# A change to a kernel

A Trainium2 kernel in raw Bass. Each change is traced through the code before it is run; then its result is given, and at the end why.

## The inputs

From the reference program:

~~~python
D_MODEL = 1024
BATCH = 1
SEQ = 256
DEPTH = 2
MIX_WIDTH = D_MODEL
ATTN_HEADS = 8
HEAD_DIM = 64
ATTN_WIDTH = ATTN_HEADS * HEAD_DIM
DILATED_PATTERNS = ((128, 1), (512, 4), (2048, 16))
QUERY_BLOCK = 128
ROPE_THETA = 500000.0
ROPE_DIM = HEAD_DIM // 4
POOL_WINDOWS = (2, 4, 8, 16)
POOL_GROUPS = len(POOL_WINDOWS)
POOL_WIDTH = MIX_WIDTH - ATTN_WIDTH
POOL_GROUP_DIM = POOL_WIDTH // POOL_GROUPS
AB_IN_WIDTH = 3 * ATTN_WIDTH + POOL_WIDTH
SGU_CHUNK = 128
SGU_GROUPS = 8
SGU_WIDTH = MIX_WIDTH
SGU_GROUP_DIM = SGU_WIDTH // SGU_GROUPS
PEER_HEADS = 8
PEER_N_KEYS = 128
PEER_EXPERTS = PEER_N_KEYS * PEER_N_KEYS
PEER_TOPK = 16
PEER_QUERY_DIM = 256
PEER_HALF_DIM = PEER_QUERY_DIM // 2
PEER_TOKEN_BLOCK = 512
N_EVEN = (DEPTH + 1) // 2
N_ODD = DEPTH // 2
RMS_EPS = 1e-6
NEG_INF = -1e30
kernel_name = "hybrid_dilated_pool_sgu_peer_encoder"
_drawn_inputs = setup_inputs
def setup_inputs(seed: int = 0) -> dict:
    key = jax.random.key(seed)
    ks = jax.random.split(key, 20)
    f32 = jnp.float32
    def nrm(k, shape, scale):
        return jax.random.normal(k, shape, f32) * scale
    return {
        "x": nrm(ks[0], (BATCH, SEQ, D_MODEL), 1.0),
        "norm_mix": 1.0 + nrm(ks[1], (DEPTH, D_MODEL), 0.02),
        "norm_ffn": 1.0 + nrm(ks[2], (DEPTH, D_MODEL), 0.02),
        "norm_final": 1.0 + nrm(ks[3], (D_MODEL,), 0.02),
        "ab_w_in": nrm(ks[4], (N_EVEN, D_MODEL, AB_IN_WIDTH), D_MODEL ** -0.5),
        "ab_w_out": nrm(ks[5], (N_EVEN, MIX_WIDTH, D_MODEL), MIX_WIDTH ** -0.5),
        "pool_w": nrm(ks[6], (N_EVEN, POOL_GROUPS, POOL_GROUP_DIM, POOL_GROUP_DIM), POOL_GROUP_DIM ** -0.5),
        "pool_scale": 1.0 + nrm(ks[7], (N_EVEN, POOL_WIDTH), 0.02),
        "c_w_in": nrm(ks[8], (N_ODD, D_MODEL, 2 * SGU_WIDTH), D_MODEL ** -0.5),
        "c_norm": 1.0 + nrm(ks[9], (N_ODD, SGU_WIDTH), 0.02),
        "c_w_s": nrm(ks[10], (N_ODD, SGU_GROUPS, SGU_CHUNK, SGU_CHUNK), SGU_CHUNK ** -0.5),
        "c_b_s": 1.0 + nrm(ks[11], (N_ODD, SGU_GROUPS, SGU_CHUNK), 0.02),
        "c_w_out": nrm(ks[12], (N_ODD, SGU_WIDTH, D_MODEL), SGU_WIDTH ** -0.5),
        "peer_w_q": nrm(ks[13], (DEPTH, D_MODEL, PEER_HEADS * PEER_QUERY_DIM), D_MODEL ** -0.5),
        "peer_sub_keys": nrm(ks[14], (DEPTH, PEER_HEADS, 2, PEER_N_KEYS, PEER_HALF_DIM), PEER_HALF_DIM ** -0.5),
        "peer_w_down": nrm(ks[15], (DEPTH, PEER_EXPERTS, D_MODEL), D_MODEL ** -0.5),
        "peer_w_up": nrm(ks[16], (DEPTH, PEER_EXPERTS, D_MODEL), PEER_HEADS ** -0.5),
    }
def setup_inputs(seed=0):
    import zlib
    import numpy as np
    out = dict(_drawn_inputs(seed))
    spreads = {}
    factors = {}
    for name, (base, spread) in spreads.items():
        noise = np.random.default_rng([zlib.crc32(name.encode()), seed]).standard_normal(out[name].shape)
        drawn = base * np.exp(spread * noise) if base else spread * noise
        out[name] = __import__('jax').numpy.asarray(drawn.astype(out[name].dtype))
    for name, factor in factors.items():
        out[name] = (out[name] * factor).astype(out[name].dtype)
    return out
~~~

## The kernel

This version passes the check below. Parts that the changes do not touch are left out, as marked.

~~~python
from contextlib import ExitStack
import numpy as np
import concourse.bass as bass
from concourse import mybir
F32 = mybir.dt.float32
F32R = mybir.dt.float32r
I32 = mybir.dt.int32
U32 = mybir.dt.uint32
ALU = mybir.AluOpType
ACT = mybir.ActivationFunctionType
AX = mybir.AxisListType
P = 128
LAYERS = 2
SEQ = 256
TILES = SEQ // P
DM = 1024
DC = DM // P
PROJ = 2048
NB = PROJ // 512
EPS = 1e-6
HALF = DM // 2
QUARTERS = 4
HEADS = 8
HD = 64
ROT = HD // 8
WINDOWS = (2, 4, 8, 16)
PATTERNS = ((128, 1), (512, 4), (2048, 16))
GROUPS = 8
RH = 8
HALVES = 2 * RH
KEYS = 128
TOPK = 16
SEGS = ((0, 1, 16), (1, 2, 8), (2, 4, 5), (4, 8, 3), (8, 16, 1))
CAND = sum((a1 - a0) * nb for a0, a1, nb in SEGS)
LOWEST = -3.0e38
BLOCKS = KEYS
RAW = 4
WHI = 4
WLO = 2
TOK = 4
SPARSE = 64
DENSE = SEQ - SPARSE
PICKS = RH * TOPK // 2
EXPERTS = KEYS * KEYS
RING = 6
OPERAND = 2 * DENSE
TGROUPS = DENSE // TOK
IN_BLOCKS, OUT_BLOCKS, Q_BLOCKS = 16, 8, 16
MIX_BLOCKS = IN_BLOCKS + OUT_BLOCKS + Q_BLOCKS
Q_FROM = IN_BLOCKS + OUT_BLOCKS
UP_FROM = MIX_BLOCKS + BLOCKS
LAYER = UP_FROM + BLOCKS
SPLIT = MIX_BLOCKS + BLOCKS
EXP_AT = (18, 48)
IDS_AT = 60
TAKE_AT = 27
G_FROM = 64
DOWN_BANKS = (0, 1, 4)
SLOTS = len(DOWN_BANKS)
G_TO = G_FROM + TGROUPS
ONES_FROM, ONES = 8, 432
EARLY = 20
def dots_after(b):
    return EARLY + max(0, min(PICKS - EARLY, (b - G_FROM - 1) * (PICKS - EARLY) // 60))
def axpys_after(b):
    return max(0, min(PICKS, (b - 7) * PICKS // 112))
TURN_QK, SCORE_BEFORE = 11, (12, 14)
MIX_BEFORE = 14
SUBK_AT = 0
WS_AT = 2048
CN_AT = 3072
BS_AT = 4096
POOLM_AT = 4608
POOLED_AT = 6656
POOLW_AT = 7680
LN_AT = 8192
ROT_AT = 8704
QT_AT = 9216
PROJ_AT = 16384
QKT_AT = 20480
VN_AT = 20480
PR_AT = 22528
PT_AT = 26624
HN_AT = 30720
GF_AT = 13312
RING_AT = BLOCKS * DENSE
SC_AT = (RING_AT, 20800)
EQ_AT = SC_AT[1] + HALVES * KEYS
CD_AT = EQ_AT + 24 * CAND
HT_AT = RING_AT + RING * DM
SMALL_FREE_AT = 24
GF_FREE_AT = 80
# ... lines 93 to 95 left out
ONES_PIECES = -(-(SC_AT[1] - G_FROM * DENSE) // ONES)
assert ONES_FROM + RAW + ONES_PIECES < IDS_AT
IDX_AT, GATE_AT, HID_AT, COEF_AT = 768, 832, 896, 960
BEST_AT, CIF_AT, IDF_AT, CI_AT = 1024, 1280, 1536, 1792
def build_trunk(nc, x_d, gam_d, gfin_d, tab_d, ident_d, iota_d, lncount_d, poolm_d, poolw_d,
                pscale_d, wm_d, ws_d, bs_d, cnorm_d, subk_d, wd_d, wu_d, gff_d, sel_d, rows_d, out_d):
    ctx = ExitStack()
    with ctx:
        def sb(name, shape, dt):
            return ctx.enter_context(nc.sbuf_tensor(name, shape, dt))
        def sem(name):
            return ctx.enter_context(nc.semaphore(name))
        arena = sb("arena", [P, BLOCKS * SEQ], F32)
        xs = sb("xs", [P, TILES, DM], F32)
# ... lines 110 to 118 left out
        gam = sb("gam", [P, 2 * LAYERS, DC], F32)
# ... lines 120 to 125 left out
        rinv = sb("rinv", [P, 3, TILES], F32)
# ... lines 127 to 132 left out
        ps = ctx.enter_context(nc.psum_tensor("ps", [P, 8, 512], F32))
        def at(start, *dims):
            size = int(np.prod(dims))
            v = arena[:, start:start + size]
            if len(dims) == 1:
                return v
            names = "abcd"[:len(dims)]
            return v.rearrange(f"p ({' '.join(names)}) -> p {' '.join(names)}",
                               **{k: d for k, d in zip(names, dims)})
        H = at(0, BLOCKS, DENSE)
# ... lines 143 to 155 left out
        hn = at(HN_AT, TILES, DM)
        qT = at(QT_AT, HALVES, SEQ)
        subk = at(SUBK_AT, HALVES, KEYS)
        scores = [at(SC_AT[t], HALVES * KEYS) for t in range(TILES)]
# ... lines 160 to 187 left out
        def pair(v):
            return v.rearrange("p (s t i) -> p s t i", s=2, t=TOK)
# ... lines 190 to 193 left out
        def down_psum(s):
            return ps[:, DOWN_BANKS[s], 0:DENSE]
        numbers, places = ps[:, 7, 0:P], iota[:, 0:CAND]
        numbers3 = numbers.unsqueeze(1).to_broadcast([P, TOK, P])
        first_sv = ps[:, 5, 0:P].rearrange("p (h k) -> p h k", h=RH)
        first_id = ps[:, 5, P:2 * P].rearrange("p (h k) -> p h k", h=RH)
        found = at(EQ_AT, 24, CAND)
        def block_of(b):
            return arena[:, bass.ds(b * DENSE, DENSE)]
        x_loaded = [sem(f"x_loaded{k}") for k in range(2)]
        consts_loaded, tabs_loaded = sem("consts_loaded"), sem("tabs_loaded")
        subk_loaded = sem("subk_loaded")
        sgu_loaded, gfin_loaded = sem("sgu_loaded"), sem("gfin_loaded")
        raw_full = [sem(f"raw_full{s}") for s in range(RAW)]
        out_stored = sem("out_stored")
        sumsq_done, total_done, std_done, rinv_done = (
            sem("sumsq_done"), sem("total_done"), sem("std_done"), sem("rinv_done"))
        hn_done, hT_psum = sem("hn_done"), sem("hT_psum")
        hh_done, hl_done = sem("hh_done"), sem("hl_done")
        tile_summed, x_ready = sem("tile_summed"), sem("x_ready")
        prime_done = sem("prime_done")
        scaled_pool, scaled_act = sem("scaled_pool"), sem("scaled_act")
        proj_sb = sem("proj_sb")
        pool_psum, pooled_sb, poolmix_psum = sem("pool_psum"), sem("pooled_sb"), sem("poolmix_psum")
        rot_done, qkT_psum, qkT_sb = sem("rot_done"), sem("qkT_psum"), sem("qkT_sb")
        s_psum, nmax_done, exp_done, p_done = sem("s_psum"), sem("nmax_done"), sem("exp_done"), sem("p_done")
        pT_psum, pT_sb, pv_psum = sem("pT_psum"), sem("pT_sb"), sem("pv_psum")
        vn_done, sgu_psum, gated_done = sem("vn_done"), sem("sgu_psum"), sem("gated_done")
        gT_psum = sem("gT_psum")
        q_summed, qT_sb, sc_psum, sc_sb = sem("q_summed"), sem("qT_sb"), sem("sc_psum"), sem("sc_sb")
        best_done, gexp_done, idg_done, idg_psum = (
            sem("best_done"), sem("gexp_done"), sem("idg_done"), sem("idg_psum"))
        whi_done, wlo_pool, wlo_dve, w_used = sem("whi_done"), sem("wlo_pool"), sem("wlo_dve"), sem("w_used")
# ... lines 227 to 234 left out
        hT_done = sem("hT_done")
# ... lines 236 to 239 left out
        def blocks(eng, body, first, last):
            with eng.Fori(first // RAW, last // RAW) as i:
                for j in range(RAW):
                    body(i * RAW + j, j)
        block = ctx.enter_context(nc.Block())
        @block.sync
        def _(sp):
            for l in range(LAYERS):
                def load(src, row, used, count, s):
                    sp.wait_ge(used, count)
                    sp.dma_start(raw[:, s, :], src[l, bass.ds(row, 1)].rearrange("b p n -> p (b n)")
                                 ).then_inc(raw_full[s], 16)
                for s in range(RAW):
                    if l:
                        sp.wait_ge(wlo_dve, l * BLOCKS - RAW + 1 + s)
                    if l == 0 and s in (0, 2):
                        k = s // 2
                        ks = slice(k * HALF, (k + 1) * HALF)
                        sp.dma_start(xs[:, :, ks], x_d[:, :, ks]).then_inc(x_loaded[k], 16)
                        if k == 0:
                            sp.dma_start(ident[:, :], ident_d).then_inc(consts_loaded, 16)
                            sp.dma_start(gam[:, :, :], gam_d).then_inc(consts_loaded, 16)
                    sp.dma_start(raw[:, s, :], wm_d[l, s]).then_inc(raw_full[s], 16)
                if l == 0:
# ... lines 264 to 272 left out
                def load_mix(b, s):
                    load(wm_d, b, wlo_pool, l * MIX_BLOCKS + b - RAW + 1, s)
# ... lines 275 to 291 left out
                def load_up(b, s):
                    load(wu_d, b, wlo_dve, l * BLOCKS + b - RAW + 1, s)
# ... lines 294 to 297 left out
            for i in range(QUARTERS):
# ... lines 299 to 302 left out
                else:
                    sp.wait_ge(hn_done, QUARTERS * LAYERS + k + 1)
                sp.dma_start(out_d[:, t, ks], hn[:, t, ks]).then_inc(out_stored, 16)
            sp.wait_ge(out_stored, 16 * QUARTERS)
        @block.gpsimd
        def _(pool):
            for l in range(LAYERS):
                def low_part(b, s, first=False):
                    n = b + l * LAYER
                    pool.wait_ge(whi_done, b + 1 + l * SPLIT)
                    if not first:
                        pool.wait_ge(w_used, n - WLO + 1)
                    nc.gpsimd.tensor_tensor(w_lo[:, s % WLO, :], raw[:, s, :],
                                            whs[:, s].bitcast(F32), ALU.subtract).then_inc(wlo_pool, 1)
                def gather(q):
                    n = q + l * 2 * PICKS
                    s = n % RING
                    if n >= RING:
                        pool.wait_ge(row_used, n - RING + 1)
                    table = rows_d if q < PICKS else wu_d.rearrange("l b p n -> (l b p) n")
                    nc.gpsimd.indirect_dma_start(
                        ring[:, s, :], None, table,
                        bass.IndirectOffsetOnAxis(ap=row_index[:, q % PICKS:q % PICKS + 1], axis=0)
                    ).then_inc(row_full[s], 16)
# ... lines 327 to 342 left out
        def _(act):
            norms, primes = [0], [0]
            def prime(func):
                if primes[0]:
                    act.wait_ge(prime_done, primes[0])
                nc.scalar.activation(primed[:, :], ident[:, 0:1], func).then_inc(prime_done, 1)
                primes[0] += 1
            def norm_stats(src, junk, ready, base, order=range(TILES)):
                norms[0] += 1
                for i in range(QUARTERS):
                    t, k = order[i // 2], i % 2
                    ks = slice(k * HALF, (k + 1) * HALF)
                    if ready is not None:
                        act.wait_ge(ready, base + i + 1)
                    nc.scalar.activation(junk[:, t, ks], src[:, t, ks], ACT.Square,
                                         accum_out=sumsq[:, k, t:t + 1]).then_inc(sumsq_done, 1)
                act.wait_ge(total_done, norms[0])
                nc.scalar.activation(std[:, :], total[:, :], ACT.Sqrt).then_inc(std_done, 1)
            def high_part(n, s, first=False):
                act.wait_ge(raw_full[s], (n - s) * (16 // RAW) + 16)
                if not first:
                    act.wait_ge(w_used, n - WHI + 1)
                nc.scalar.activation(whs[:, s], raw[:, s, :], ACT.Copy).then_inc(whi_done, 1)
            def high_parts(first, last):
                blocks(act, high_part, first, last)
            def split_chunks(ready, base, bank, scale, chunks=range(DC)):
                for c in chunks:
                    act.wait_ge(ready, base + c // 2 + 1)
                    src = ps[:, bank + c // 2, c % 2 * SEQ:(c % 2 + 1) * SEQ]
                    nc.scalar.activation(hh[:, c, :], src, ACT.Copy, scale=scale(c)).then_inc(hh_done, 1)
            high_part(0, 0, first=True)
            act.wait_ge(consts_loaded, 32)
            for l in range(LAYERS):
# ... lines 376 to 382 left out
                def high(b):
                    high_part(b + l * LAYER, b % RAW)
# ... lines 385 to 389 left out
                def take_projection(f):
                    act.wait_ge(rinv_done, in_norm)
                    for i in range(QUARTERS):
                        t, k = divmod(i, 2)
# ... lines 394 to 398 left out
                        if l == 0:
                            o = f * DM + k * 512
                            nc.scalar.activation(proj[:, t, o:o + 512], src, ACT.Copy,
                                                 scale=rinv[:, 0, t:t + 1]).then_inc(proj_sb, 1)
                        else:
                            dst = (u_sb if f else v_sb)[:, t, k * 512:(k + 1) * 512]
                            nc.scalar.activation(dst, src, ACT.Gelu_apprx_tanh,
                                                 scale=rinv[:, 0, t:t + 1]).then_inc(proj_sb, 1)
                for b in range(6, 12):
                    high(b)
                if l == 0:
                    def exponents(h):
                        act.wait_ge(nmax_done, h + 1)
                        for t in range(TILES):
                            p = probs[:, h, t * SEQ:(t + 1) * SEQ]
                            nc.scalar.activation(p, p, ACT.Exp, bias=rowmax[:, h, t:t + 1],
                                                 accum_out=rowsum[:, h, t:t + 1]).then_inc(exp_done, 1)
                    def take_probsT(h):
                        act.wait_ge(pT_psum, h + 1)
                        nc.scalar.activation(probsT[:, h, :], ps[:, h % 4, :], ACT.Copy).then_inc(pT_sb, 1)
                    take_projection(0)
                    prime(ACT.Exp)
# ... lines 421 to 429 left out
                    for g in range(len(WINDOWS)):
                        act.wait_ge(pool_psum, g + 1)
                        nc.scalar.activation(pooledT[:, g, :], ps[:, 4 + g, 0:SEQ],
                                             ACT.Copy).then_inc(pooled_sb, 1)
                    exponents(5)
                    take_probsT(0)
                    for g in range(len(WINDOWS)):
                        act.wait_ge(poolmix_psum, g + 1)
                        nc.scalar.activation(hh[:, 4 + g, :], ps[:, 4 + g, SEQ:2 * SEQ], ACT.Copy,
                                             scale=pscale[:, g:g + 1]).then_inc(hh_done, 1)
                    take_probsT(1)
                    exponents(6)
# ... lines 442 to 453 left out
                    for j in range(HEADS // 2):
                        act.wait_ge(pv_psum, j + 1)
                        nc.scalar.activation(hh[:, j, :], ps[:, j, 0:SEQ], ACT.Copy).then_inc(hh_done, 1)
                else:
                    prime(ACT.Gelu_apprx_tanh)
                    take_projection(0)
                    high(12)
                    prime(ACT.Sqrt)
                    norm_stats(v_sb, vn, proj_sb, 8 * l)
                    for b in range(13, 16):
                        high(b)
                    prime(ACT.Gelu_apprx_tanh)
                    for b in range(16, 19):
                        high(b)
                    take_projection(1)
                    high(19)
                    split_chunks(gT_psum, 0, near, lambda c: 1.0)
                    for b in range(20, Q_FROM):
                        high(b)
                prime(ACT.Sqrt)
                for b in range(Q_FROM, Q_FROM + 3):
                    high(b)
                norm_stats(xs, hn, x_ready, 8 * l)
                high(Q_FROM + 3)
                split_chunks(hT_psum, 8 * l + 4, 4, lambda c: gam[:, 2 * l + 1, c:c + 1])
                def take_queries(f):
                    for i in range(4 * f, 4 * f + 4):
                        if i % 4 < 3:
                            act.wait_ge(q_summed, 6 * l + 3 * f + i % 4 + 1)
                        else:
                            act.wait_ge(w_used, l * LAYER + Q_FROM + (f + 1) * DC)
                        nc.scalar.activation(qT[:, 2 * i:2 * i + 2, :],
                                             ps[:, i, :].rearrange("p (c t) -> p c t", t=SEQ),
                                             ACT.Copy).then_inc(qT_sb, 1)
                act.wait_ge(hng_done, l + 1)
                act.wait_ge(hl_done, 3 * DC * (l + 1))
                for b in range(Q_FROM + 4, Q_FROM + 12):
                    high(b)
                    if b < Q_FROM + 8:
                        for c in (2 * (b - Q_FROM - 4), 2 * (b - Q_FROM - 4) + 1):
                            o = c % 2 * SEQ + SPARSE
                            nc.scalar.activation(hT[:, c, :], ps[:, 4 + c // 2, o:o + DENSE], ACT.Copy,
                                                 scale=gam[:, 2 * l + 1, c:c + 1]).then_inc(hT_done, 1)
                take_queries(0)
                high_parts(l * LAYER + Q_FROM + 12, l * LAYER + MIX_BLOCKS)
                take_queries(1)
                for i in range(8):
                    act.wait_ge(sc_psum, 8 * l + i + 1)
                    nc.scalar.activation(scores[i // 4][:, i % 4 * 512:(i % 4 + 1) * 512],
                                         ps[:, i, :], ACT.Copy).then_inc(sc_sb, 1)
                def take_hidden(b):
                    act.wait_ge(w_used, b + 1 + l * LAYER + MIX_BLOCKS)
                    nc.scalar.activation(block_of(b), down_psum(b % SLOTS), ACT.Gelu_apprx_tanh).then_inc(h_done, 1)
                def activate_hidden(b):
                    act.wait_ge(w_used, b + 1 + l * LAYER + MIX_BLOCKS)
                    part = down_psum(b % SLOTS)
                    nc.scalar.activation(part, part, ACT.Gelu_apprx_tanh).then_inc(h_psum, 1)
                def write_ones(i):
                    if i == 0:
                        act.wait_ge(h_rows_psum, l + 1)
                    first = G_FROM * DENSE + i * ONES
                    size = min(first + ONES, SC_AT[1]) - first
                    nc.scalar.activation(arena[:, first:first + size],
                                         ident[:, 0:1].to_broadcast([P, size]), ACT.Copy, scale=0.0,
                                         bias=1.0).then_inc(ones_done, 1)
                def take_picks():
                    act.wait_ge(idg_done, TILES * l + 1)
                    for half in range(2):
                        here, picks = slice(half * SPARSE, (half + 1) * SPARSE), slice(half * PICKS, (half + 1) * PICKS)
                        nc.scalar.activation(row_index[here], idf[0:SPARSE, 0, picks], ACT.Copy,
                                             bias=float(l * EXPERTS)).then_inc(picks_taken, 1)
                        nc.scalar.activation(row_gate[here], bb[0:SPARSE, picks], ACT.Copy).then_inc(picks_taken, 1)
                def scale_first(g):
                    act.wait_ge(oh1_equal, g + 1 + l * TGROUPS)
                    for k in range(TOK):
                        t = SPARSE + g * TOK + k
                        nc.scalar.activation(oh1g[:, g % 2, k, :], oh1g[:, g % 2, k, :], ACT.Copy,
                                             scale=gT[:, t:t + 1]).then_inc(oh1_done, 1)
                bb = ret[:, BEST_AT:BEST_AT + TILES * P]
                prime(ACT.Gelu_apprx_tanh)
                take_hidden(0)
                take_hidden(1)
                for b in range(RAW, BLOCKS):
# ... lines 537 to 546 left out
                    if b == IDS_AT:
                        act.wait_ge(idg_done, TILES * (l + 1))
                        late = BLOCKS * DENSE - SC_AT[1]
                        nc.scalar.activation(arena[:, SC_AT[1]:BLOCKS * DENSE], ident[:, 0:1].to_broadcast([P, late]),
                                             ACT.Copy, scale=0.0, bias=1.0).then_inc(ones_done, 1)
                    if G_FROM <= b < G_TO:
                        scale_first(b - G_FROM)
                def round_hidden(b, s):
                    nc.scalar.activation(parts[:, s, :, 0], block_of(b), ACT.Copy).then_inc(ghhi_done, 1)
                def up(b, s):
                    high_part(b + l * LAYER + UP_FROM, s)
                    round_hidden(b, s)
# ... lines 559 to 577 left out
                for k in range(2):
                    nc.scalar.activation(joined[:, k * HALF:(k + 1) * HALF], ps[:, 4 + k, :],
                                         ACT.Copy).then_inc(tile_out, 1)
                if l + 1 < LAYERS:
                    high_parts((l + 1) * LAYER, (l + 1) * LAYER + RAW)
            prime(ACT.Sqrt)
            norm_stats(xs, vn, x_ready, 8 * LAYERS - 4, order=(1, 0))
            act.wait_ge(rinv_done, norms[0])
            for k in range(2):
                part = hn[:, 0, k * HALF:(k + 1) * HALF]
                act.wait_ge(scaled_pool, k + 1)
                nc.scalar.activation(part, part, ACT.Copy, scale=rinv[:, 0, 0:1]).then_inc(scaled_act, 1)
        @block.tensor
        def _(pe):
            def mm(out, lhsT, rhs, start=True, stop=True, shared=False):
                return nc.tensor.matmul(out, lhsT, rhs, start=start, stop=stop, skip_group_check=shared)
            def transpose_tokens(src, bank, done, pairs=range(DC // 2)):
                for i in pairs:
                    for c in (2 * i, 2 * i + 1):
                        for t in range(TILES):
                            o = (c % 2) * SEQ + t * P
                            last = nc.tensor.transpose(ps[:, bank + i, o:o + P],
                                                       src[:, t, c * P:(c + 1) * P], ident[:, :])
                    last.then_inc(done, 1)
            def high_ready(b, l):
                pe.wait_ge(whi_done, (b if b < MIX_BLOCKS else b - BLOCKS) + 1 + l * SPLIT)
            def low_ready(b, l):
                pe.wait_ge(wlo_pool, b + 1 + l * MIX_BLOCKS)
            def products(part, c, w, t, banks, start=False, stop=False):
                for k in range(2):
                    last = mm(ps[:, banks + 2 * t + k, :], part[:, c, t * P:(t + 1) * P],
                              w[:, k * HALF:(k + 1) * HALF], start, stop)
                return last
            def tokens_times_block(operand_low, low, c, s, banks, first):
                for t in range(TILES):
                    products(hh, c, whs[:, s], t, banks, start=first)
                pe.wait_ge(*operand_low)
                for t in range(TILES):
                    products(hl, c, whs[:, s], t, banks)
                pe.wait_ge(*low)
                for t in range(TILES):
                    last = products(hh, c, w_lo[:, s % WLO], t, banks)
                last.then_inc(w_used, 1)
            def last_tokens_times_block(operand_low, low, c, s, banks):
                for t in range(TILES):
                    products(hh, c, whs[:, s], t, banks)
                    pe.wait_ge(*operand_low)
                    products(hl, c, whs[:, s], t, banks)
                    pe.wait_ge(*low)
                    products(hh, c, w_lo[:, s % WLO], t, banks, stop=True).then_inc(
                        w_used if t else tile_summed, 1)
            pe.wait_ge(consts_loaded, 32)
            for l in range(LAYERS):
                near, far = 4 * l, 4 - 4 * l
                def transpose_half(src, bank, done, k):
                    transpose_tokens(src, bank, done, range(k * DC // 4, (k + 1) * DC // 4))
                def transpose_halves(src, bank, done, ready, base):
                    for k in range(2):
                        pe.wait_ge(ready, base + TILES * (k + 1))
                        transpose_half(src, bank, done, k)
                def multiply(b, i, c, operand, banks):
                    pe.wait_ge(hh_done, 3 * DC * l + operand)
                    high_ready(b, l)
                    operand_low, low = (hl_done, 3 * DC * l + operand), (wlo_pool, b + 1 + l * MIX_BLOCKS)
                    if i < DC - 1:
                        tokens_times_block(operand_low, low, c, b % RAW, banks, i == 0)
                    else:
                        last_tokens_times_block(operand_low, low, c, b % RAW, banks)
                for b in range(IN_BLOCKS):
                    if b == 0 or b == 2:
                        k = b // 2
                        if l == 0:
                            pe.wait_ge(x_loaded[k], 16)
                        else:
                            pe.wait_ge(x_ready, 8 * l - 1 + k)
                        transpose_half(xs, far, hT_psum, k)
                    if b == 0 and l:
                        pe.wait_ge(x_ready, 8 * l)
                    if l == 0:
                        if b == TURN_QK:
# ... lines 658 to 682 left out
                    if b == DC:
                        pe.wait_ge(hl_done, 3 * DC * l + DC)
                    multiply(b, c, c, DC if f else c + 1, far if f else near)
                if l == 0:
# ... lines 687 to 712 left out
                    for i in range(len(WINDOWS)):
                        transpose_probs(2 + i)
                        if i == 0:
                            pe.wait_ge(hl_done, DC + len(WINDOWS))
                        multiply(IN_BLOCKS + i, i, 4 + i, DC + len(WINDOWS), far)
                    transpose_probs(HEADS - 2)
# ... lines 719 to 722 left out
                            r = slice(h % 2 * HD, (h % 2 + 1) * HD)
                            for k in range(TILES):
                                v = proj[:, k, 2 * 512 + h * HD:2 * 512 + (h + 1) * HD]
                                last = mm(ps[r, j, 0:SEQ], v, probsT[:, h, k * SEQ:(k + 1) * SEQ],
                                          k == 0, k == TILES - 1)
                        last.then_inc(pv_psum, 1)
                    for j in range(HEADS // 2):
                        multiply(IN_BLOCKS + 4 + j, 4 + j, j, DC + len(WINDOWS) + j + 1, far)
                else:
                    for k in range(2):
                        pe.wait_ge(gated_done, 3 + k)
                        transpose_half(u_sb, near, gT_psum, k)
                    pe.wait_ge(proj_sb, 8 * LAYERS)
                    for c in range(DC):
                        multiply(IN_BLOCKS + c, c, c, DC + c + 1, far)
                transpose_halves(hn, 4, hT_psum, hn_done, QUARTERS * l)
                for b in range(Q_BLOCKS):
                    f, c = divmod(b, DC)
                    operand = DC * (3 * l + 2) + (DC if f else c + 1)
                    pe.wait_ge(hh_done, operand)
                    if b:
                        pe.wait_ge(hl_done, operand)
                    high_ready(Q_FROM + b, l)
                    if b == DC:
                        pe.wait_ge(hT_done, DC * (l + 1))
                    s = b % RAW
                    def queries(m):
                        return ps[:, 4 * f + m // 2, m % 2 * SEQ:(m % 2 + 1) * SEQ], slice(m * P, (m + 1) * P)
                    def add(m, w, part, start=False, stop=False):
                        out, ms = queries(m)
                        return mm(out, w[:, ms], part[:, c, :], start and m % 2 == 0, stop, shared=True)
                    w = w_lo[:, s % WLO]
                    if c == DC - 1:
                        low_ready(Q_FROM + b, l)
                        for m in range(8):
                            add(m, whs[:, s], hh)
                            add(m, whs[:, s], hl)
                            last = add(m, w, hh, stop=True)
                            if m % 2:
# ... lines 762 to 767 left out
                    else:
                        for m in range(8):
                            add(m, whs[:, s], hh, start=True)
                        pe.wait_ge(hl_done, operand)
                        for m in range(8):
                            add(m, whs[:, s], hl)
# ... lines 774 to 786 left out
                def down(b):
                    s, slot, n = b % RAW, b % SLOTS, b + MIX_BLOCKS + l * LAYER
                    pe.wait_ge(raw_full[s], (n - s) * (16 // RAW) + 16)
                    if b < SLOTS:
                        pe.wait_ge(sc_sb, 8 * l + DOWN_BANKS[slot] + 1)
                    elif b - SLOTS < G_FROM:
                        pe.wait_ge(h_done, b - SLOTS + 1 + l * G_FROM)
# ... lines 794 to 799 left out
                def token_gates(g):
                    pe.wait_ge(oh2_done, g + 1 + l * TGROUPS)
                    pe.wait_ge(oh1_done, (g + 1 + l * TGROUPS) * TOK)
                    if g > 1:
                        pe.wait_ge(gmul_done, g - 1 + l * TGROUPS)
                    for k in range(TOK):
                        last = mm(ps[:, 5 + g % 2, k * P:(k + 1) * P], oh2[:, g % 2, k, :], oh1g[:, g % 2, k, :])
                    last.then_inc(g_mm, 1)
                for b in range(ONES_FROM):
                    down(b)
                pe.wait_ge(hng_done, l + 1)
                pe.wait_ge(sc_sb, 8 * l + 4)
                for k in range(2):
                    last = mm(ps[:, 2 + k, :], sel[:, 2, :], gff[:, k * HALF:(k + 1) * HALF])
                last.then_inc(h_rows_psum, 1)
                for b in range(ONES_FROM, IDS_AT):
                    down(b)
                pe.wait_ge(sc_sb, 8 * (l + 1))
                pe.wait_ge(idg_done, TILES * (l + 1))
                for t in range(TILES):
# ... lines 820 to 833 left out
                def both_halves(out, lhsT, w, start=False, stop=False):
                    for k in range(2):
                        last = mm(out[:, k, :], lhsT, w[:, k * HALF:(k + 1) * HALF], start, stop, shared=True)
                    return last
                first_tile, second_tile = ps[:, 6:8, :], ps[:, 4:6, :]
                def up(b, s, first=False):
                    high, low = whs[:, s], w_lo[:, s % WLO]
                    high_ready(b + UP_FROM, l)
                    pe.wait_ge(ghhi_done, b + l * BLOCKS + 1)
                    both_halves(first_tile, parts[:, s, SPARSE:DENSE, 0], high, start=first)
                    pe.wait_ge(ghlo_done, b + l * BLOCKS + 1)
                    both_halves(first_tile, parts[:, s, SPARSE:DENSE, 1], high)
                    both_halves(second_tile, second_parts[:, s], high, start=first)
                    pe.wait_ge(wlo_dve, b + l * BLOCKS + 1)
                    both_halves(first_tile, parts[:, s, SPARSE:DENSE, 0], low)
                    both_halves(second_tile, second_parts[:, s], low).then_inc(w_used, 1)
                def last_up(b, s):
                    high, low = whs[:, s], w_lo[:, s % WLO]
                    high_ready(b + UP_FROM, l)
                    pe.wait_ge(ghhi_done, b + l * BLOCKS + 1)
                    both_halves(first_tile, parts[:, s, SPARSE:DENSE, 0], high)
                    pe.wait_ge(ghlo_done, b + l * BLOCKS + 1)
                    both_halves(second_tile, second_parts[:, s], high)
                    pe.wait_ge(wlo_dve, b + l * BLOCKS + 1)
                    both_halves(second_tile, second_parts[:, s], low, stop=True).then_inc(second_summed, 1)
                    both_halves(first_tile, parts[:, s, SPARSE:DENSE, 1], high)
                    both_halves(first_tile, parts[:, s, SPARSE:DENSE, 0], low, stop=True).then_inc(w_used, 1)
# ... lines 861 to 871 left out
        def _(dve):
            steps = [0]
            norms = [0]
            def step(ins):
                steps[0] += 1
                return ins.then_inc(dve_step, 1)
            def settle():
                dve.wait_ge(dve_step, steps[0])
# ... lines 880 to 895 left out
            def norm_tokens():
                norm_scale(2)
                for i in range(QUARTERS):
                    k, t = divmod(i, TILES)
                    ks = slice(k * HALF, (k + 1) * HALF)
                    nc.vector.tensor_scalar(hn[:, t, ks], xs[:, t, ks], rinv[:, 2, t:t + 1], None,
                                            ALU.mult).then_inc(hn_done, 1)
            hh_seen = [0]
            def split_chunks(chunks, bank_of, scale):
                for i, c in enumerate(chunks):
                    hh_need = hh_seen[0] + (i // 2 * 2 + 2)
                    dve.wait_ge(hh_done, hh_need)
                    bank, o = bank_of(c)
                    src = ps[:, bank, o:o + SEQ]
                    if scale is None:
                        ins = nc.vector.tensor_tensor(hl[:, c, :], src, hh[:, c, :].bitcast(F32), ALU.subtract)
                    else:
                        ins = nc.vector.scalar_tensor_tensor(hl[:, c, :], src, scale(c),
                                                             hh[:, c, :].bitcast(F32), ALU.mult, ALU.subtract)
                    ins.then_inc(hl_done, 1)
                hh_seen[0] += len(chunks)
            def paired(bank):
                return lambda c: (bank + c // 2, c % 2 * SEQ)
            def add_tile(t, bank):
                for k in range(2):
                    part = xs[:, t, k * HALF:(k + 1) * HALF]
                    nc.vector.tensor_tensor(part, part, ps[:, bank + k, :], ALU.add).then_inc(x_ready, 1)
            dve.wait_ge(consts_loaded, 32)
            for l in range(LAYERS):
# ... lines 925 to 927 left out
                if l == 0:
# ... lines 929 to 938 left out
                        def turned(out, part, by):
                            step(nc.vector.scalar_tensor_tensor(out, part, rinv[:, 0, t:t + 1], by,
                                                                ALU.mult, ALU.mult))
# ... lines 942 to 954 left out
                    def weigh(h):
                        dve.wait_ge(s_psum, h + 1)
                        step(nc.vector.scalar_tensor_tensor(probs[:, h, :], ps[:, h % 4, :], HD ** -0.5,
                                                            lncount, ALU.mult, ALU.add))
                        settle()
                        nc.vector.reduce_max(rowmax[:, h, :], probs[:, h, :].rearrange(
                            "p (t k) -> p t k", k=SEQ), AX.X, negate=True).then_inc(nmax_done, 1)
                    def normalise(h):
                        dve.wait_ge(exp_done, TILES * (h + 1))
                        step(nc.vector.reciprocal(rowinv[:, h, :], rowsum[:, h, :]))
                        settle()
                        for t in range(TILES):
                            p = probs[:, h, t * SEQ:(t + 1) * SEQ]
                            nc.vector.tensor_scalar(p, p, rowinv[:, h, t:t + 1], None,
                                                    ALU.mult).then_inc(p_done, 1)
# ... lines 970 to 976 left out
                    def normalise_last():
                        normalise(HEADS - 2)
                        normalise(HEADS - 1)
                    for g in range(len(WINDOWS)):
                        dve.wait_ge(hh_done, hh_seen[0] + g + 1)
                        nc.vector.scalar_tensor_tensor(
                            hl[:, 4 + g, :], ps[:, 4 + g, SEQ:2 * SEQ], pscale[:, g:g + 1],
                            hh[:, 4 + g, :].bitcast(F32), ALU.mult, ALU.subtract).then_inc(hl_done, 1)
                    hh_seen[0] += len(WINDOWS)
                    normalise_last()
                    for j in range(HEADS // 2):
                        dve.wait_ge(hh_done, hh_seen[0] + j + 1)
                        nc.vector.tensor_tensor(hl[:, j, :], ps[:, j, 0:SEQ], hh[:, j, :].bitcast(F32),
                                                ALU.subtract).then_inc(hl_done, 1)
                    hh_seen[0] += HEADS // 2
                else:
# ... lines 993 to 1001 left out
                        biased = ps[:, near + i, :].rearrange("p (g c) -> p g c", c=P)
                        step(nc.vector.tensor_tensor(biased, biased, bias, ALU.add))
                    settle()
                    for i in range(QUARTERS):
                        t, k = divmod(i, 2)
                        ks = slice(k * HALF, (k + 1) * HALF)
                        dve.wait_ge(proj_sb, 12 + i + 1)
                        nc.vector.tensor_tensor(u_sb[:, t, ks], u_sb[:, t, ks], ps[:, near + i, :],
                                                ALU.mult).then_inc(gated_done, 1)
                    split_chunks(range(DC), paired(near), None)
                dve.wait_ge(tile_summed, 3 * (l + 1))
                add_tile(0, far)
                dve.wait_ge(w_used, l * LAYER + Q_FROM)
                add_tile(1, far + 2)
                dve.wait_ge(x_ready, 8 * l + 4)
                norm_tokens()
                split_chunks(range(DC), paired(4), lambda c: gam[:, 2 * l + 1, c:c + 1])
                def top16(rows, t):
                    for r in range(0, len(rows), 4):
                        some = rows[r:r + 4]
                        for half in (slice(0, 8), slice(8, 16)):
                            settle()
                            for vals, top, pos in some:
                                step(nc.vector.max(top[:, half], vals))
                            settle()
                            for vals, top, pos in some:
                                step(nc.vector.max_index(pos[:, half], top[:, half], vals))
                            if half.start == 0:
                                settle()
                                for vals, top, pos in some:
                                    step(nc.vector.match_replace(vals, top[:, half], vals, LOWEST))
                            early_dot(t)
                def wait_row(q):
                    n = q + 2 * l * PICKS
                    dve.wait_ge(row_full[n % RING], 16 * (n // RING + 1))
                def dots(first, last):
                    for q in range(first, last):
                        wait_row(q)
                        row = ring[:, (q + 2 * l * PICKS) % RING, :]
                        nc.vector.scalar_tensor_tensor(row, row, 1.0, h_rows, ALU.mult, ALU.mult,
                                                       accum_out=row_hid[:, q:q + 1]).then_inc(row_used, 1)
                early = [0]
                def early_dot(t):
                    if t:
                        if not early[0]:
                            dve.wait_ge(h_rows_psum, l + 1)
                        dots(early[0], early[0] + 1)
                        early[0] += 1
                for t in range(TILES):
                    dve.wait_ge(sc_sb, 8 * l + 4 * (t + 1))
                    top16([(scores[t][:, n * KEYS:(n + 1) * KEYS], sv[:, t, n, :], si[:, t, n, :])
                           for n in range(HALVES)], t)
# ... lines 1054 to 1056 left out
                    if t == 0:
                        dve.wait_ge(sc_sb, 8 * (l + 1))
                        dve.wait_ge(hng_done, l + 1)
                        step(nc.vector.tensor_copy(numbers, iota[:, :]))
# ... lines 1061 to 1111 left out
                def low_part(b, s):
                    n = b + l * LAYER + UP_FROM
                    dve.wait_ge(whi_done, b + MIX_BLOCKS + 1 + l * SPLIT)
                    dve.wait_ge(w_used, n - WLO + 1)
                    nc.vector.tensor_tensor(w_lo[:, s % WLO, :], raw[:, s, :], whs[:, s].bitcast(F32),
                                            ALU.subtract).then_inc(wlo_dve, 1)
                gates_before, hiddens_before = l * TGROUPS, l * (BLOCKS - G_FROM)
                def build_first(g):
                    if g > 1:
                        dve.wait_ge(g_mm, g - 1 + gates_before)
                    keys = i1T[:, SPARSE + g * TOK:SPARSE + (g + 1) * TOK].unsqueeze(2).to_broadcast([P, TOK, P])
                    nc.vector.tensor_tensor(oh1g[:, g % 2], numbers3, keys, ALU.is_equal).then_inc(oh1_equal, 1)
                def build_second(g):
                    keys = i2T[:, SPARSE + g * TOK:SPARSE + (g + 1) * TOK].unsqueeze(2).to_broadcast([P, TOK, P])
                    nc.vector.tensor_tensor(oh2[:, g % 2], numbers3, keys, ALU.is_equal).then_inc(oh2_done, 1)
                def gate(g, hiddens):
                    dve.wait_ge(g_mm, g + 1 + gates_before)
                    if hiddens:
                        dve.wait_ge(hmul_done, hiddens + hiddens_before)
                    part = H[:, :, g * TOK:(g + 1) * TOK]
                    nc.vector.tensor_tensor(part, part, ps[:, 5 + g % 2, :].rearrange("p (t i) -> p i t", t=TOK),
                                            ALU.mult).then_inc(gmul_done, 1)
                def hidden(b, gates=TGROUPS):
                    dve.wait_ge(h_psum, b - G_FROM + 1 + hiddens_before)
                    dve.wait_ge(gmul_done, gates + gates_before)
                    part = block_of(b)
                    nc.vector.tensor_tensor(part, part, down_psum(b % SLOTS), ALU.mult).then_inc(hmul_done, 1)
                def axpys(first, last):
                    for j in range(first, last):
                        q = PICKS + j
                        wait_row(q)
                        row, coef = ring[:, (q + 2 * l * PICKS) % RING, :], row_coef[:, j:j + 1]
                        if j == 0:
                            ins = nc.vector.tensor_scalar(sums, row, coef, None, ALU.mult)
                        else:
                            dve.wait_ge(row_used, q + 2 * l * PICKS)
                            ins = nc.vector.scalar_tensor_tensor(sums, row, coef, sums, ALU.mult, ALU.add)
                        ins.then_inc(row_used, 1)
# ... lines 1150 to 1173 left out
                def low_hidden(b, s):
                    dve.wait_ge(ghhi_done, b + l * BLOCKS + 1)
                    nc.vector.tensor_tensor(parts[:, s, :, 1], block_of(b),
                                            parts[:, s, :, 0].bitcast(F32), ALU.subtract).then_inc(ghlo_done, 1)
# ... lines 1178 to 1226 left out
def kernel(**inputs):
# ... lines 1228 to 1232 left out
    def column_blocks(w):
        w = w.reshape(LAYERS, DC, P, -1, DM).transpose(0, 3, 1, 2, 4)
        return w.reshape(LAYERS, -1, P, DM)
# ... lines 1236 to 1263 left out
    for name in order:
        arr = _np.ascontiguousarray(arrays[name])
        feeds[f"in_{name}"] = arr
        args.append(nc.dram_tensor(f"in_{name}", arr.shape, _mybir.dt.from_np(arr.dtype),
                                   kind="ExternalInput").ap())
    out = nc.dram_tensor("out", (P, TILES, DM), _mybir.dt.float32, kind="ExternalOutput").ap()
# ... lines 1270 to 1273 left out
~~~

## The check

Each version is built for the chip and then run in the instruction-level simulator with its race detector on. The run must end, and the outputs must be finite and agree with the reference within bounds. A version can fail by a data race, a semaphore race, a deadlock, NaN or inf, wrong values, a read of memory that it has not written, or a refusal by the build. The simulator fills memory that was never written with NaN and refuses most reads of bytes that still belong to an earlier tile.

## Change 1, to the kernel above

~~~diff
--- before.py
+++ after.py
@@ -208,7 +208,7 @@
         out_stored = sem("out_stored")
         sumsq_done, total_done, std_done, rinv_done = (
             sem("sumsq_done"), sem("total_done"), sem("std_done"), sem("rinv_done"))
-        hn_done, hT_psum = sem("hn_done"), sem("hT_psum")
+        hn_done, hT_psum, normed_psum = sem("hn_done"), sem("hT_psum"), sem("normed_psum")
         hh_done, hl_done = sem("hh_done"), sem("hl_done")
         tile_summed, x_ready = sem("tile_summed"), sem("x_ready")
         prime_done = sem("prime_done")
@@ -473,9 +473,10 @@
                 prime(ACT.Sqrt)
                 for b in range(Q_FROM, Q_FROM + 3):
                     high(b)
+                split_chunks(hT_psum, 8 * l + 4, 4, lambda c: gam[:, 2 * l + 1, c:c + 1])
                 norm_stats(xs, hn, x_ready, 8 * l)
+                query_norm = norms[0]
                 high(Q_FROM + 3)
-                split_chunks(hT_psum, 8 * l + 4, 4, lambda c: gam[:, 2 * l + 1, c:c + 1])
                 def take_queries(f):
                     for i in range(4 * f, 4 * f + 4):
                         if i % 4 < 3:
@@ -486,10 +487,10 @@
                                              ps[:, i, :].rearrange("p (c t) -> p c t", t=SEQ),
                                              ACT.Copy).then_inc(qT_sb, 1)
                 act.wait_ge(hng_done, l + 1)
-                act.wait_ge(hl_done, 3 * DC * (l + 1))
                 for b in range(Q_FROM + 4, Q_FROM + 12):
                     high(b)
                     if b < Q_FROM + 8:
+                        act.wait_ge(normed_psum, (DC // 2) * (l + 1))
                         for c in (2 * (b - Q_FROM - 4), 2 * (b - Q_FROM - 4) + 1):
                             o = c % 2 * SEQ + SPARSE
                             nc.scalar.activation(hT[:, c, :], ps[:, 4 + c // 2, o:o + DENSE], ACT.Copy,
@@ -497,10 +498,11 @@
                 take_queries(0)
                 high_parts(l * LAYER + Q_FROM + 12, l * LAYER + MIX_BLOCKS)
                 take_queries(1)
+                act.wait_ge(rinv_done, query_norm)
                 for i in range(8):
                     act.wait_ge(sc_psum, 8 * l + i + 1)
-                    nc.scalar.activation(scores[i // 4][:, i % 4 * 512:(i % 4 + 1) * 512],
-                                         ps[:, i, :], ACT.Copy).then_inc(sc_sb, 1)
+                    nc.scalar.activation(scores[i // 4][:, i % 4 * 512:(i % 4 + 1) * 512], ps[:, i, :], ACT.Copy,
+                                         scale=rinv[:, 2, i // 4:i // 4 + 1]).then_inc(sc_sb, 1)
                 def take_hidden(b):
                     act.wait_ge(w_used, b + 1 + l * LAYER + MIX_BLOCKS)
                     nc.scalar.activation(block_of(b), down_psum(b % SLOTS), ACT.Gelu_apprx_tanh).then_inc(h_done, 1)
@@ -631,10 +633,6 @@
                 near, far = 4 * l, 4 - 4 * l
                 def transpose_half(src, bank, done, k):
                     transpose_tokens(src, bank, done, range(k * DC // 4, (k + 1) * DC // 4))
-                def transpose_halves(src, bank, done, ready, base):
-                    for k in range(2):
-                        pe.wait_ge(ready, base + TILES * (k + 1))
-                        transpose_half(src, bank, done, k)
                 def multiply(b, i, c, operand, banks):
                     pe.wait_ge(hh_done, 3 * DC * l + operand)
                     high_ready(b, l)
@@ -735,7 +733,9 @@
                     pe.wait_ge(proj_sb, 8 * LAYERS)
                     for c in range(DC):
                         multiply(IN_BLOCKS + c, c, c, DC + c + 1, far)
-                transpose_halves(hn, 4, hT_psum, hn_done, QUARTERS * l)
+                for k in range(2):
+                    pe.wait_ge(x_ready, 8 * l + 3 + k)
+                    transpose_half(xs, 4, hT_psum, k)
                 for b in range(Q_BLOCKS):
                     f, c = divmod(b, DC)
                     operand = DC * (3 * l + 2) + (DC if f else c + 1)
@@ -743,6 +743,10 @@
                     if b:
                         pe.wait_ge(hl_done, operand)
                     high_ready(Q_FROM + b, l)
+                    if b == DC // 2:
+                        pe.wait_ge(hn_done, QUARTERS * (l + 1))
+                        pe.wait_ge(hl_done, 3 * DC * (l + 1))
+                        transpose_tokens(hn, 4, normed_psum)
                     if b == DC:
                         pe.wait_ge(hT_done, DC * (l + 1))
                     s = b % RAW
@@ -1014,8 +1018,8 @@
                 dve.wait_ge(w_used, l * LAYER + Q_FROM)
                 add_tile(1, far + 2)
                 dve.wait_ge(x_ready, 8 * l + 4)
+                split_chunks(range(DC), paired(4), lambda c: gam[:, 2 * l + 1, c:c + 1])
                 norm_tokens()
-                split_chunks(range(DC), paired(4), lambda c: gam[:, 2 * l + 1, c:c + 1])
                 def top16(rows, t):
                     for r in range(0, len(rows), 4):
                         some = rows[r:r + 4]
~~~

### Trace

1. Hunks in order.
 - Semaphore `normed_psum` is added.
 - ACT: the query `split_chunks` (banks 4..7 to `hh`) moves before `norm_stats`; `query_norm = norms[0]` is recorded.
 - ACT: the `hl_done` wait before the `hT` copies goes; a `normed_psum` wait of `(DC // 2) * (l + 1)` comes.
 - ACT: the score copies gain `scale=rinv[:, 2, t]` and a `rinv_done` wait.
 - PE: `transpose_halves` is deleted. The query operand is transposed from `xs` on `x_ready` 8l+3 and 8l+4.
 - PE: at `b == 4`, `hn` is transposed into banks 4..7, incrementing `normed_psum`.
 - DVE: `split_chunks` moves before `norm_tokens`.

2. Algebra. The queries become (x·gam)W rather than (x·rinv·gam)W. Both products up to the scores are linear, and rinv is one number per token. Scores bank i holds tile `i // 4` (it is copied to `scores[i // 4]`) with tokens on partitions, so `rinv[:, 2, i // 4:i // 4 + 1]` restores the factor per row. `hT` still comes from `hn` times `gam`. The high/low split has relative precision, so the size of x does not weaken it. Values agree.

3. `x_ready` on PE. `add_tile(0, far)` increments it for (t0,k0), (t0,k1), then `add_tile(1, far + 2)` for (t1,k0), (t1,k1): values 8l+1 to 8l+4. Transpose half 0 reads columns 0..511 of both tiles, written at 8l+1 and 8l+3; the wait is 8l+3. Half 1 needs 8l+4 and waits for it. Both agree.

4. Do those transposes overwrite banks still being read? For l=0, far=4: tile 0 reads banks 4,5 and tile 1 reads 6,7. Half 0 writes banks 4,5 after 8l+3, when only the read of bank 7 may be running. Half 1 writes 6,7 after 8l+4. For l=1, far=0: banks 4..7 held the gT transposes, read by ACT for `hh` and DVE for `hl`; `multiply` waited `hl_done` for all eight chunks before. Queries f=0 write banks 0..3, which for l=1 are the residual sums: the 8l+4 wait on PE precedes them. For l=0 banks 0..3 held pv, whose `hl_done` was waited on in `multiply`. No conflict.

5. ACT `split_chunks(hT_psum, 8 * l + 4, 4, ...)`. Per layer `hT_psum` gains 4 from the input and 4 here, so chunk 0 waits 8l+5, chunk 7 waits 8l+8. It overwrites `hh`, which the output-projection matmuls read. Those matmuls precede the transposes on PE, and the Trainium skill's TensorE page states that MATMULs complete in program order, so `hT_psum` covers them. DVE writes `hl` only after `hh_done`, waiting for both chunks of a bank, so ACT and DVE are not in one bank together.

6. Deadlock in the swapped order? ACT: `high(Q_FROM..+2)`, split, `norm_stats`, `high(Q_FROM+3)`. DVE: split (needs `hh_done` from the ACT split), then `norm_tokens`, whose statistics come from ACT after its split. PE transposes need only `x_ready` from DVE, issued earlier. `high(Q_FROM+2)` needs `w_used` of Q_FROM-1, one short of the last output block. No cycle there.

7. The wait at `b == 4`. PE first needs `high_ready(Q_FROM + 4)`: ACT issues that after `hng_done`, before its first `normed_psum` wait. That high part needs `w_used` of Q_FROM+1, given by PE at b=0. `hn_done` 4(l+1) comes from `norm_tokens`; `hl_done` 24(l+1) comes from the DVE split before it. Neither needs PE past its first transposes. The producer of `hng_done` is in left-out lines; it was already needed before `high(Q_FROM+4)`, hence before PE block 4.

8. Further trips: ACT at b=Q_FROM+7 needs `w_used` Q_FROM+4, which is PE block 3 finished, and its other wait is on transposes issued before block 4's matmuls. PE at b=8 needs `high_ready(Q_FROM + 8)`, then `hT_done` 8(l+1); all eight copies stand before `high(Q_FROM+8)` on ACT. That high part needs `w_used` Q_FROM+5, from block 4. The chain advances.

9. Banks 4..7 at b=4. The earlier x transposes are read by ACT (`hh`) and DVE (`hl`). `hl_done` 24(l+1) means all DVE reads done, and each followed `hh_done`. The new transposes then write; `hT` copies wait `normed_psum` 4(l+1), all four banks. Does removing the ACT `hl_done` wait expose a read beside DVE? `pe.wait_ge(hl_done, 3 * DC * (l + 1))` before the transposes closes it. Queries f=1 write banks 4..7 only after `hT_done`. The f=0 accumulation is in banks 0..3; per the Trainium skill's PSUM page, a write clears bits only in its own bank, so interleaving transposes spoils no group.

10. Arena aliasing. HT_AT = 24576 + 6·1024 = 30720 = HN_AT, so if `hT` is at HT_AT (its view is left out), its 1536 words lie over `hn`. The first `hT` copy would now overwrite `hn` while PE may still transpose it. ACT waits for all four `normed_psum` increments before the copy for c=0, so every PE read of `hn` is finished. The other reader is behind `hng_done`, waited before the loop. ACT's junk squares into `hn` precede DVE's values: `norm_scale` is left out, but it uses sums available after those squares. This aliasing question has its closing waits.

11. `rinv[:, 2]` on ACT. Shape [P,3,TILES] makes index 2 legal, and [P,1] is a legal scale operand. `norm_tokens` writes it through `norm_scale(2)`, whose increment of `rinv_done` is unseen; the end's `act.wait_ge(rinv_done, norms[0])` in passing code counts one per norm. Even without it, ACT saw `normed_psum`, which follows `hn_done`, produced after `rinv[:, 2]`. The next write of this slot is in layer 1, after DVE has waited `sc_sb`. Neither stale nor raced.

12. The removed `transpose_halves` has its only printed call replaced; PE lines are partly left out, and no printed line uses it. `hn` is complete at transposition: four `hn_done` per layer and PE waits 4(l+1). The transposes of `xs` and `hn` are plain fp32 with `ident`, as at the layer start.

13. Weighing: no fault is found in the printed lines. The riskiest new access is PE's late read of `hn` and rewrite of banks 4..7 around the ACT copies into `hT`; `act.wait_ge(normed_psum, (DC // 2) * (l + 1))` together with PE's `hl_done` wait closes it. The remaining doubt lies in left-out lines that might depend on the old moment of `hT_psum`. The forecast is that the version passes.

Verdict before the run: it passes the check (chance of passing: 87 in 100).

### Result

The version passed the check. It also gave the right result on a Trainium2 chip.

## Why change 1 passed

A near version failed with a data race:

~~~text
RaceCondition: Single-core race (core 0)
WRITE(arena) without proper synchronization with prior op READ(arena) which is PE instruction #513, but this WRITE is only synchronized with PE instructions through #512.
Prior Instruction I-4279 :  PE Matmult out=[dt.float32@ps_set+2560:[[4096, 128], [1, 128]]] in=[dt.float32@ident_set:[[128, 128], [1, 128]], dt.float32@arena_set+30976:[[32768, 128], [1, 128]]] start_tensor_calc=True stop_tensor_calc=True is_transpose=True tile_size=(128, 128) tile_position=(0, 0) 
[cut]
~~~

From that version to this one:

~~~diff
--- before.py
+++ after.py
@@ -491,5 +491,5 @@
                     high(b)
                     if b < Q_FROM + 8:
-                        act.wait_ge(normed_psum, (DC // 2) * l + b - Q_FROM - 3)
+                        act.wait_ge(normed_psum, (DC // 2) * (l + 1))
                         for c in (2 * (b - Q_FROM - 4), 2 * (b - Q_FROM - 4) + 1):
                             o = c % 2 * SEQ + SPARSE
~~~

The easiest place to break is the shared arena range. `HN_AT` is 30720, and `HT_AT` is `RING_AT + RING * DM` = 24576 + 6144 = 30720. The view of `hT` is left out, but the near run's message fits its lying there: a write to `arena` was ordered only through PE instruction 512, while PE instruction 513, a transpose, still read the arena.

The change moves the transposes of `hn` to PE block 4 and lets ACT write `hT` soon after. Each bank's transposes read a different 256-column range of both tiles of `hn`, so the first `hT` copies overwrite columns that later banks still need. The near version waited `(DC // 2) * l + b - Q_FROM - 3`, that is 4l+1 for the first pair: one bank finished, three still to be read. The message's read at 30976 is `hn` column 256, the first chunk of the second bank, which fits exactly.

The present line `act.wait_ge(normed_psum, (DC // 2) * (l + 1))` asks for 4l+4, the last increment of the layer, before the first copy. By the skill's TensorE page, MATMULs complete in program order, so that increment covers every read. On PE, `pe.wait_ge(hl_done, 3 * DC * (l + 1))` keeps banks 4 to 7 from being rewritten while ACT or DVE reads the old transposes.

The trace in hindsight. The forecast was right. Step 10 decided it: it computed 30720 for both offsets and closed the overlap with the wait for all four `normed_psum` increments, the wait whose weaker form raced.

Step 11's "The next write of this slot is in layer 1, after DVE has waited `sc_sb`" fits the printed lines: layer 1 reaches `norm_scale(2)` in `norm_tokens` only after layer 0's `dve.wait_ge(sc_sb, 8 * (l + 1))`, though the body of `norm_scale` is left out. Steps 7, 10 and 11 rested on left-out lines (`hng_done`, the `hT` view, `norm_scale`).

The pass settles in the simulator the doubts about bank reuse, the `rinv` scale and the order of the two splits; the chip run gave the right result too.

To carry over. When a per-bank wait guards writes into memory that overlaps the source of the transposes, check that it covers the last transpose reading that source, not only the one that filled the bank being copied.
